# A change to a kernel

A Trainium2 kernel in raw Bass. Each change is traced through the code before it is run; then its result is given, and at the end why.

## The inputs

From the reference program:

~~~python
D_MODEL = 1024
BATCH = 1
SEQ = 512
DEPTH = 2
DEC_BATCH = 1
DEC_SEQ = 32
PAST_LEN = 256
CHUNK = 64
PLE_DIM = 256
EPS = 1e-6
GM_CHUNK = 128
GM_GROUPS = 8
GM_DIM = D_MODEL
GM_GDIM = GM_DIM // GM_GROUPS
SSM_HEADS = 16
SSM_HEAD_DIM = 64
SSM_DIM = SSM_HEADS * SSM_HEAD_DIM
SSM_GROUPS = 2
SSM_STATE = 128
SSM_CONV = 4
SSM_CONV_DIM = SSM_DIM + 2 * SSM_GROUPS * SSM_STATE
RET_HEADS = 8
RET_DK = 128
RET_DV = 256
RET_QK = RET_HEADS * RET_DK
RET_V = RET_HEADS * RET_DV
ROPE_BASE = 10000.0
D_FF = 2816
FFN_CONV = 3
IN0 = 2 * GM_DIM + SSM_DIM + SSM_CONV_DIM + SSM_HEADS
MIX0 = GM_DIM + SSM_DIM
IN1 = 2 * RET_QK + 2 * RET_V
SPLIT0 = (GM_DIM, 2 * GM_DIM, 2 * GM_DIM + SSM_DIM, 2 * GM_DIM + SSM_DIM + SSM_CONV_DIM)
SPLIT1 = (RET_QK, 2 * RET_QK, 2 * RET_QK + RET_V)
kernel_name = 'chunk_causal_gmlp_ssd_retention_convffn_step'
~~~

The reference program's inputs, by name, type and shape:

~~~text
x_prompt: float32 [1, 512, 1024]
x_sample: float32 [1, 32, 1024]
state_ssm_conv: float32 [1, 3, 1536]
state_ssm: float32 [1, 16, 64, 128]
state_ret: float32 [1, 8, 128, 256]
state_ffn_conv: float32 [2, 1, 2, 2816]
p_prompt: float32 [2, 1, 512, 256]
p_sample: float32 [2, 1, 32, 256]
norm_mix: float32 [2, 1024]
norm_ffn: float32 [2, 1024]
norm_ple: float32 [2, 1024]
norm_final: float32 [1024]
l0_w_in: float32 [1024, 4624]
gm_v_gain: float32 [1024]
gm_w_s: float32 [8, 128, 128]
gm_b_s: float32 [8, 128]
ssm_conv_w: float32 [4, 1536]
ssm_conv_b: float32 [1536]
ssm_dt_bias: float32 [16]
ssm_a_log: float32 [16]
ssm_d: float32 [16]
ssm_norm: float32 [1024]
l0_w_out: float32 [2048, 1024]
l1_w_in: float32 [1024, 6144]
ret_norm: float32 [2048]
l1_w_out: float32 [2048, 1024]
ffn_w_gate: float32 [2, 1024, 2816]
ffn_w_up: float32 [2, 1024, 2816]
ffn_conv_w: float32 [2, 3, 2816]
ffn_conv_b: float32 [2, 2816]
ffn_w_down: float32 [2, 2816, 1024]
ple_w_gate: float32 [2, 1024, 1024]
ple_w_proj: float32 [2, 256, 1024]
~~~

## The kernel

This version passes the check below. Parts that the changes do not touch are left out, as marked.

~~~python
import numpy as np
P = 128
TP, TS = 512, 32
T = TP + TS
HALF = 256
D = 1024
KD = D // P
D_FF = 2816
FT = D_FF // P
FFN_PARTS = (8, 8, 6)
GROUPS = 8
SH, SP_, SN = 16, 64, 128
XBC = (SH * SP_ + 2 * 2 * SN) // P
RH, RDK, RDV = 8, 128, 256
PAST = 256
CH = 128
NC = TP // CH
EPS = 1e-6
RING = 4
VT = (NC + 1) * P
# ... lines 21 to 49 left out
class At:
    def __init__(self, c, k=0, i=None):
        self.c, self.k, self.i = c, k, i
    def __add__(self, n):
        return At(self.c + n, self.k, self.i)
    def __mul__(self, n):
        return At(self.c * n, self.k * n, self.i)
    def div(self, n):
        assert self.k % n == 0
        return At(self.c // n, self.k // n, self.i)
    def mod(self, n):
        assert self.k % n == 0
        return self.c % n
    @property
    def v(self):
        return self.c if self.i is None or not self.k else self.i * self.k + self.c
# ... lines 66 to 77 left out
def build(nc, A, O):
# ... lines 79 to 81 left out
    F = mybir.dt.float32
# ... lines 83 to 99 left out
    with ctx:
        def sb(name, cols, dt=F):
            return ctx.enter_context(nc.sbuf_tensor(name, [P, cols], dt))
        sems = {}
        def sem(name):
            if name not in sems:
                sems[name] = ctx.enter_context(nc.semaphore(name))
            return sems[name]
# ... lines 108 to 113 left out
        arena = sb("arena", ARENA)
# ... lines 115 to 117 left out
        SLAB = 8 * P
# ... lines 119 to 124 left out
        ones = sb("ones", P)
        tri = sb("tri", P)
# ... lines 127 to 141 left out
        class Region:
            def __init__(self, at=0):
                self.at = at
            def take(self, n):
                v = arena[:, self.at:self.at + n]
                self.at += n
                assert self.at <= ARENA, self.at
                return v
        V_OVER = GROUPS * VT - KD * T
        bc_tok = arena[:, 0:512]
        NP_ = (NC + 1) * SH
        xbc = arena[:, V_OVER:V_OVER + XBC * T]
        r = Region(V_OVER)
        v_buf = r.take(3 * T)
        v_sq = r.take(2 * VT)
        gain_rows = r.take(D)
        p_a, p_b, p_c = (r.take(NP_) for _ in range(3))
        assert r.at <= V_OVER + XBC * T
        temps = V_OVER + XBC * T
        r = Region(temps)
        xpad = r.take(2 * (T + 6))
        conv = r.take(2 * (T + 3))
# ... lines 164 to 173 stand in the diff
        gpad = r.take(2 * (T + 4))
        facc = r.take(2 * (T + 2))
        fsg = r.take(2 * T)
        fsgr = r.take(2 * T)
        hid = r.take(2 * T)
        p_proj = r.take(KD * T)
        p_raw = p_proj[:, 0:2 * T]
        gate_t = r.take(2 * T)
        TABLES = r.at
        cos_q, sin_q, cos_k, sin_k = (r.take(T) for _ in range(4))
        dmat = r.take(RH * CH)
        qdec = r.take(RH * CH)
# ... lines 186 to 196 left out
        proj = ctx.enter_context(nc.psum_tensor("proj", [P, 4, 512], F))
        Q = ctx.enter_context(nc.psum_tensor("Q", [P, 4, 512], F))
# ... lines 199 to 212 left out
        def four(ap):
            return ap.rearrange("p (a b) -> p a b", a=4)
        def out_prompt(g, rows=P):
            q = g.mod(2)
            return proj[0:rows, 2 * q:2 * q + 2, 0:HALF]
        def out_sample(g, rows=P):
# ... lines 219 to 221 left out
        def nsem(kind):
            return sem("norm_" + kind)
# ... lines 224 to 257 left out
        def split_high(act, s):
# ... lines 259 to 262 left out
            nc.scalar.activation(w_hi[:, c:c + width], w_raw[:, c:c + width], ACT.Copy).then_inc(w_hi_done, 1)
# ... lines 264 to 278 left out
        def act_root(act, name):
            act.wait_ge(nsem("ms"), ncount(name, "ms", 1))
            nc.scalar.activation(rstd_root[:, 0:HALF], Q[:, 2, 0:HALF], ACT.Sqrt, bias=eps[:, 0:1], scale=1.0 / D)
            nc.scalar.activation(rstd_root[:, HALF:T], Q[:, 3, 0:HALF + TS], ACT.Sqrt, bias=eps[:, 0:1],
                                 scale=1.0 / D).then_inc(nsem("root"), 1)
# ... lines 284 to 292 left out
        def act_square(act, name, n, src):
# ... lines 294 to 296 left out
            nc.scalar.activation(sq[:, q * T:(q + 1) * T], src, ACT.Square).then_inc(nsem("sq"), 1)
# ... lines 298 to 325 left out
        block = ctx.enter_context(nc.Block())
        NORM = {"n_in": ("mix0", 0), "n_yb": ("ssm_norm", 1), "n_ffn0": ("ffn0", 0), "n_ple0": ("ple0", 0),
                "n_mix1": ("mix1", 1), "n_ffn1": ("ffn1", 1), "n_ple1": ("ple1", 1)}
        HID = (1, 0)
        Y_POOL = 3
# ... lines 331 to 345 stand in the diff
        def heads(eng, head, between, drain=None):
            head("heads_a", At(0), 0)
            with eng.Fori(0, 2) as i:
                head("heads_a", At(1, 2, i), 0)
                head("heads_a", At(2, 2, i), 0)
            between()
            for h in (5, 6, 7):
                head("heads_b", At(h), 5)
            if drain:
                drain()
        @block.sync
# ... lines 357 to 363 stand in the diff
                    slot = s.mod(RING)
                    if s.k or s.c >= RING:
                        sp.wait_ge(w_lo_done, (s + (1 - RING)).v)
# ... lines 367 to 373 stand in the diff
                    each(sp, ph.slabs, one)
            def store(dst, src):
                sp.dma_start(dst, src).then_inc(stored, 16)
            def first(n):
                sp.dma_start(w_raw[:, n * SLAB:(n + 1) * SLAB],
                             A["w_v"][n:n + 1, :, :].rearrange("a p w -> (a p) w")).then_inc(w_loaded[n], 16)
            first(0)
            sp.dma_start(vec[:, :], A["vec"]).then_inc(sem("vec_in"), 16)
            for k in range(1, KD, 2):
                sp.dma_start(x[:, k * T:(k + 1) * T], A["x"][:, k * T:(k + 1) * T]).then_inc(sem(f"x_in{k}"), 16)
                if k == 1:
                    first(1)
            load(ones[:, :], A["ones"])
# ... lines 387 to 389 left out
            sp.dma_start(gain_rows, A["gain_rows"]).then_inc(sem("gain_in"), 16)
            for dst, name in ((tri, "tri"), (head_rows, "head_rows"), (conv_state, "conv_state"),
                              (ffn_state, "ffn_state")):
                load(dst[:, :], A[name])
            for dst, name in ((w_spatial, "w_spatial"), (bs_pad, "bs_pad")):
                sp.dma_start(dst, A[name]).then_inc(sem("gm_in"), 16)
# ... lines 396 to 402 stand in the diff
            sp.wait_ge(sem("s_new"), 4 * (NC + 1))
            store(O["ssm_prompt"], s_prompt)
            store(O["ssm_sample"], s_sample)
            for name in ("down00", "gu01"):
                weights(name)
            for layer in range(2):
                if layer:
                    weights("heads_a")
                    weights("ret_a")
                    weights("heads_b")
                    weights("ret_b")
                    weights("gu10")
                    weights("down10")
# ... lines 416 to 421 left out
            sp.wait_ge(sem("f_tailed"), 2 * FT)
            store(O["ffn_tail"], ffn_tail[:, :])
            for k in range(Y_POOL, KD):
                sp.wait_ge(sem("y_out"), KD - Y_POOL + k - Y_POOL + 1)
                store(O["y"][:, k * T:(k + 1) * T], p_proj[:, k * T:(k + 1) * T])
            sp.wait_ge(stored, 16 * (4 + KD))
            sp.wait_ge(sem("gm_v_out"), 16)
        @block.gpsimd
        def _(pool):
            sub, mul = ALU.subtract, ALU.mult
            def phase(name, job=None, per=4, late=None):
                def one(n):
                    last = not n.k and n.c == late
                    if not last:
                        low_ahead(pool, PH[name], n)
                    if job:
                        job(n)
                    if last:
                        low_ahead(pool, PH[name], n)
# ... lines 441 to 449 left out
            nc.gpsimd.tensor_tensor(w_dt_lo[:, :], w_dt[:, :], w_dt_hi[:, :], sub).then_inc(sem("wdt_lo"), 1)
# ... lines 451 to 508 left out
        def _(act):
            def run(dst, src, f, signal=None, **kw):
                ins = nc.scalar.activation(dst, src, f, **kw)
                if signal:
                    ins.then_inc(sem(signal), 1)
                return ins
            def phase(name, job=None, per=4, peel=0, late=None):
                def one(n):
                    last = not n.k and n.c == late
                    if not last:
                        split_ahead(act, PH[name], n)
                    if job:
                        job(n)
                    if last:
                        split_ahead(act, PH[name], n)
# ... lines 524 to 536 left out
            for k in range(KD):
                act.wait_ge(sem(f"x_in{k}"), 16)
                run(part(op_hi[0], k, 0, T), part(x, k, 0, T), ACT.Copy, scale=col("mix0", k)).then_inc(nsem("hi"), 1)
# ... lines 540 to 567 left out
            def ya_high(g):
                act.wait_ge(sem("gm_ya"), 2 * g + 2)
                run(part(op_hi[1], g, 0, T), ya[:, (g % 2) * T:(g % 2 + 1) * T], ACT.Copy, "gm_hi")
            for n in range(KD):
# ... lines 572 to 576 left out
                if n == 1:
                    act.wait_ge(sem("gm_sum"), GROUPS)
                    run(ms_v, ms_v, ACT.Sqrt, "gm_root", bias=eps[:, 0:1], scale=1.0 / P)
                    act.wait_ge(consts_in, 16 * N_CONSTS)
                    run(a_row[:, :], head_rows[:, SH:2 * SH], ACT.Exp)
                    act.wait_ge(sem("dt_bias"), 1)
# ... lines 583 to 588 stand in the diff
                    run(dte, dte, ACT.Exp)
                    run(etot, etot, ACT.Exp, "decays")
                if n == 5:
                    act.wait_ge(sem("gm_vn"), GROUPS)
                    tok = v_tok[0:TS, :].rearrange("p (g e) -> p g e", g=GROUPS)
                    act.dma_start(O["gm_v"].rearrange("p (g e) -> p g e", g=GROUPS), tok[:, :, TP:VT])\
                        .then_inc(sem("gm_v_out"), 16)
                if n > U_FIRST:
                    ya_high(n - U_FIRST - 1)
            def conv_first(n):
# ... lines 599 to 601 left out
                act.wait_ge(tile_read, PH["xbc"].g0 + n + 1)
                run(conv[:, q * (T + 3):(q + 1) * (T + 3)], xpad[:, at:at + T + 3], ACT.Identity, "x_tap",
                    bias=col("ssm_b", n), scale=col("ssm_w", n))
            def conv_out(n):
                q = n % 2
                act.wait_ge(sem("x_steps"), n * 5 + 5)
                tail = xpad[:, q * (T + 6) + TP - TS:(q + 1) * (T + 6)].rearrange("p (a b) -> p a b", a=2)
                run(part(conv_tail, n, 0, 6, 6).rearrange("p (a b) -> p a b", a=2), tail[:, :, TS:TS + 3], ACT.Copy,
                    "conv_tailed")
# ... lines 611 to 616 stand in the diff
                conv_first(n)
                if n <= GROUPS - late:
# ... lines 619 to 631 stand in the diff
                act.wait_ge(sem("x_turned"), 3 * p + 3)
                q2 = Q[0:rows, 2, :]
                if rows == CH:
                    run(bc_tok[0:rows, :], q2, ACT.Copy, "x_copied")
                else:
# ... lines 637 to 660 stand in the diff
                chunk(p, TS if p == 0 else CH)
            def z_job(n):
                q = n.mod(2)
                act.wait_ge(tile_read, (n + (PH["z"].g0 + 1)).v)
                zb = z_buf[:, q * T:(q + 1) * T]
                run(zb, zb, ACT.Silu, "z_silu")
                act.wait_ge(sem("yb_made"), (n + 1).v)
                act_operand(act, "n_yb", n, part(xbc, n, 0, T))
# ... lines 669 to 676 left out
            for layer in range(2):
                if layer:
# ... lines 679 to 689 left out
                    def turn4(h):
                        act.wait_ge(sem("r_state"), (h * 5 + 5).v)
                        for name, src in (("ret_prompt", s_hist[:, (NC - 1) * RDV:]), ("ret_sample", s_out)):
                            dst = O[name][ds(h.v, 1), :, :].rearrange("a p e -> (a p) e") if h.k else O[name][h.c, :, :]
                            act.dma_start(dst, src).then_inc(sem("ret_stored"), 16)
# ... lines 695 to 743 left out
                for part_, nt in enumerate(FFN_PARTS):
                    gu = PH[f"gu{layer}{part_}"]
                    def gate_up(n, off=off, gu=gu):
                        t = n.div(2) + (off + layer * FT)
                        q = n.div(2).mod(2)
                        if n.mod(2) == 0:
# ... lines 750 to 752 left out
                            dst = part(ffn_tail, t, 0, 4, 4).rearrange("p (a b) -> p a b", a=2)
# ... lines 754 to 765 left out
                    if layer == 0 and part_ == 0:
                        act.wait_ge(stored, 16 * 3)
                        for dst, t_ in ((cos_q, "cos_q"), (sin_q, "sin_q"), (cos_k, "cos_k"), (sin_k, "sin_k"),
                                        (dmat, "dmat"), (qdec, "qdec")):
                            act.dma_start(dst, A[t_]).then_inc(sem("tables_in"), 16)
# ... lines 771 to 828 left out
        def _(pe):
            def mm(out, w, o, start=True, stop=True):
                return nc.tensor.matmul(out, w, o, start=start, stop=stop)
            def phase(name, ops, ready=None, per=4, hook=None, k0=0, start=0):
                ph = PH[name]
                def one(n):
                    slab(pe, ph, n, ops, ready, k0)
                    if hook and not n.k and n.c == 0:
                        hook()
# ... lines 838 to 854 left out
            def products(n, w, o, ks, first=False, last=False):
                slot, q = n % RING, n % 2
                for k in ks:
                    for half in range(2):
                        size = HALF if half == 0 else HALF + TS
                        at = k * T + half * HALF
                        ins = mm(proj[:, 2 * q + half, 0:size], w[:, slot * SLAB + k * P:slot * SLAB + (k + 1) * P],
                                 o[:, at:at + size], start=first and k == 0, stop=last and k == KD - 1)
                return ins
            def first_pair():
# ... lines 865 to 882 left out
                for k in range(KD):
                    pe.wait_ge(nsem("lo"), k + 1)
                    ins = products(0, w_hi, lo, (k,), last=True)
                ins.then_inc(tile_done, 1)
# ... lines 887 to 919 left out
            def spatial(g):
                pe.wait_ge(sem("gm_vn"), g + 1)
                if g >= 2:
                    pe.wait_ge(sem("gm_ya"), 2 * g - 2)
                q = 2 * (g % 2)
                bias = bs_pad[:, g * P:(g + 1) * P]
                for c in range(NC):
                    at = g * VT + c * P
                    mm(Q[:, q, c * CH:(c + 1) * CH], ones[:, :], bias, stop=False)
                    mm(Q[:, q, c * CH:(c + 1) * CH], v_tok[:, at:at + P], w_spatial[:, g * P:(g + 1) * P], start=False,
                       stop=True)
                mm(Q[:, q + 1, 0:TS], ones[:, :], bias[:, 0:TS], stop=False)
                mm(Q[:, q + 1, 0:TS], v_tok[:, g * VT + TP:(g + 1) * VT], w_spatial[:, g * P:g * P + TS],
                   start=False).then_inc(sem("gm_s"), 1)
            def cs_sums():
# ... lines 935 to 941 stand in the diff
                    v_turn(KD - 1)
                elif n == 1:
                    pe.wait_ge(tile_read, DT_GROUP + 1)
                    pe.wait_ge(sem("gm_sq"), KD - 1)
                    pe.wait_ge(sem("v_gained"), KD - 1)
                    for c in range(NC + 1):
                        rows = CH if c < NC else TS
                        last = nc.tensor.transpose(Q[0:rows, 0, c * SH:(c + 1) * SH], dt_t[0:SH, c * CH:c * CH + rows],
                                                   ident[0:SH, 0:SH])
                    last.then_inc(sem("dt_turned"), 1)
                if n == U_FIRST:
                    pe.wait_ge(sem("gm_mask"), 1)
# ... lines 954 to 959 stand in the diff
                    cs_sums()
            for n in range(XBC):
                slab(pe, PH["xbc"], At(n), 0)
                if KD - U_FIRST + n < GROUPS:
                    spatial(KD - U_FIRST + n)
            slab(pe, PH["outa"], At(0), 1, (sem("gm_lo"), 1))
            done = [KD]
            def between(tiles):
                for at in range(done[0], done[0] + tiles):
                    slab(pe, PH["outa"], At(at // KD), 1, ks=range(at % KD, at % KD + 1))
                done[0] += tiles
            def chunk(p, rows):
                c = NC if p == 0 else p - 1
                cols = lambda f: xbc[:, f * T + c * CH:f * T + c * CH + rows]
                state = s_sample if p == 0 else s_prompt
                hc = c * SH
# ... lines 976 to 984 stand in the diff
                if p:
                    pe.wait_ge(sem("s_new"), 4 * p)
                for g in range(2):
                    nc.tensor.transpose(Q[0:rows, 2, g * P:(g + 1) * P], cols(8 + g), ident[:, :])
# ... lines 989 to 1048 stand in the diff
            phase("z", 0)
            phase("outb", 1, (nsem("lo"), ncount("n_yb", "lo", 1)), hook=norm("n_yb"))
            for layer in range(2):
                if layer:
                    def turn1(h):
                        pe.wait_ge(sem("r_kq"), (h * 2 + 2).v)
                        pe.wait_ge(sem("r_mix"), (h * 4 + 1).v)
                        for c in range(NC):
                            t = slice(c * CH, (c + 1) * CH)
                            last = mm(Q[:, 0, t], k_t[:, t], q_t[:, t])
                        last.then_inc(sem("r_scores"), 1)
                        mm(Q[0:TS, 1, 0:TS], k_t[:, TP:T], q_t[:, TP:T])
# ... lines 1061 to 1075 left out
                    def turn3(h):
# ... lines 1077 to 1082 left out
                        mm(Q[:, 1, 0:RDV], k_tok[0:TS, NC * RDK:], rv_tok[0:TS, NC * RDV:]).then_inc(sem("r_kv"), 1)
                    def turn4(h):
# ... lines 1085 to 1092 left out
                        mm(out, qd[:, TP:T], s_in, start=False).then_inc(sem("r_y"), 1)
# ... lines 1094 to 1189 left out
            for half, (at, size, chunks) in enumerate(HALVES):
                cols = slice(chunks[0], chunks[-1] + 1)
# ... lines 1192 to 1195 left out
                mm(Q[:, half, cols], ident[:, :], zeros[:, cols], start=False).then_inc(sem("last_ms"), 1)
            for half, (at, size, chunks) in enumerate(HALVES):
                spread(half, chunks)
        def retention_dve(dve, scaled, add_to_x, group):
            add, sub, mul = ALU.add, ALU.subtract, ALU.mult
# ... lines 1201 to 1208 left out
            def turn1(h):
                over = lambda b: b.unsqueeze(1).broadcast_to([P, NC, CH])
                dve.wait_ge(sem("r_scores"), (h + 1).v)
                tt(four(sc[:, 0:TP]), four(Q[:, 0, :]), over(table(dmat, h)), mul).then_inc(sem("r_scd"), 1)
                tt(four(qd[:, 0:TP]), four(q_t[:, 0:TP]), over(table(qdec, h)), mul).then_inc(sem("r_scd"), 1)
# ... lines 1214 to 1221 left out
            def turn3(h):
# ... lines 1223 to 1225 left out
                for c in range(1, NC):
                    dve.wait_ge(sem("r_state"), (h * 5 + c).v)
                    stt(out=s_hist[:, c * RDV:(c + 1) * RDV], in0=s_hist[:, (c - 1) * RDV:c * RDV],
                        scalar=col("g_chunk", h), in1=Q[:, 2 + c // 2, (c % 2) * RDV:(c % 2 + 1) * RDV],
                        op0=mul, op1=add).then_inc(sem("r_state"), 1)
# ... lines 1231 to 1233 left out
            def turn4(h):
# ... lines 1235 to 1251 left out
                for c in range(NC + 1):
                    rows = CH if c < NC else TS
                    nc.vector.tensor_scalar(yn[0:rows, c * RDV:(c + 1) * RDV], y(c), mv[0:rows, 2 * c:2 * c + 1],
                                            sd[0:rows, c:c + 1], sub, mul).then_inc(sem("r_norm"), 1)
# ... lines 1256 to 1268 left out
            def rope(h, r_, g):
                m = h * 2 + r_
                dst, cos = ((k_t, cos_k), (q_t, cos_q))[r_]
                scaled(g, lambda c, w: rot[:, c:c + w])
                dve.wait_ge(tile_read, (g + 1).v)
                tt(dst, rot, cos, mul).then_inc(sem("r_rope"), 1)
                dve.wait_ge(sem("r_rope"), (m + 1).v)
                dve.wait_ge(sem("r_sin"), (m + 1).v)
                tt(dst, dst, rot_sw, add).then_inc(sem("r_kq"), 1)
# ... lines 1278 to 1309 left out
        def _(dve):
            add, sub, mul = ALU.add, ALU.subtract, ALU.mult
            tt = nc.vector.tensor_tensor
            stt = nc.vector.scalar_tensor_tensor
            def scaled(g, dst, signal=None, rows=P, factor=None, f_at=0):
# ... lines 1315 to 1319 left out
                tt(dst(TP, TS), out_sample(g, rows), by[0:rows, f_at + TP:f_at + T], mul).then_inc(tile_read, 1)
            def add_to_x(g, n):
                dve.wait_ge(tile_done, (g + 1).v)
                tt(two(part(x, n, 0, TP)), out_prompt(g), two(part(x, n, 0, TP)), add)
                tt(part(x, n, TP, TS), out_sample(g), part(x, n, TP, TS), add).then_inc(tile_read, 1)
# ... lines 1325 to 1342 left out
            for k in range(KD):
# ... lines 1344 to 1347 left out
                tt(ssq[:, :], ssq[:, :], sq[:, q * T:(q + 1) * T], add).then_inc(nsem("ssq"), 1)
# ... lines 1349 to 1379 left out
            def link(ins):
                steps[0] += 1
                ins.then_inc(sem("dt_steps"), 1)
# ... lines 1383 to 1386 left out
            def dt_bias():
# ... lines 1388 to 1392 left out
                tt(by_head(dt_b), by_head(dt_b), spread(head_rows[:, 0:SH]), add).then_inc(sem("dt_bias"), 1)
            def dt_softplus():
# ... lines 1395 to 1409 left out
                nc.vector.memset(da[64:128, n_:], 0.0).then_inc(sem("da_done"), 1)
            def dt_sums():
                dve.wait_ge(sem("cs_mm"), 1)
                link(nc.vector.tensor_copy(cs, Q[:, 2, 0:NP_]))
                nc.vector.tensor_copy(etot, Q[:, 2, 128:128 + NP_])
                tt(dte, Q[:, 2, 128:128 + NP_], cs, sub).then_inc(sem("cs_copied"), 1)
# ... lines 1416 to 1422 left out
            def ya_out(g):
# ... lines 1424 to 1429 left out
                tt(ya[:, at:at + TP], Q[:, q, :], part(u_g, g, 0, TP), mul).then_inc(sem("gm_ya"), 1)
                tt(ya[:, at + TP:at + T], Q[:, q + 1, 0:TS], part(u_g, g, TP, TS), mul).then_inc(sem("gm_ya"), 1)
# ... lines 1432 to 1466 left out
            for n in range(XBC):
# ... lines 1468 to 1479 left out
                dve.wait_ge(tile_read, (group("xbc", n) + 1).v)
                for tap in range(1, 4):
                    dve.wait_ge(sem("x_steps"), n * 5 + 1 + tap)
                    stt(out=acc, in0=xpad[:, at + tap:at + tap + T + 3], scalar=col("ssm_w", n + tap * XBC), in1=acc,
                        op0=mul, op1=add).then_inc(sem("x_steps"), 1)
                if late + n <= GROUPS:
                    ya_low(late + n - 1)
            add_to_x(group("outa", 0), At(0))
            dve.wait_ge(sem("decays"), 1)
            dve.wait_ge(sem("s_in_loaded"), 16)
            def chunk(p, rows):
                c = NC if p == 0 else p - 1
                state = s_sample if p == 0 else s_prompt
                heads3 = lambda b: b[0:rows, :].rearrange("p (h q) -> p h q", q=SP_)
                per_head = lambda b, h0, nh, rows: b[0:rows, c * SH + h0:c * SH + h0 + nh].unsqueeze(2)\
# ... lines 1495 to 1548 stand in the diff
                        y = xbc[:, f * T + c * CH:f * T + c * CH + rows]
# ... lines 1550 to 1560 stand in the diff
                chunk(p, TS if p == 0 else CH)
            dve.wait_ge(sem("y_stored"), 2 * (NC + 1))
            def z_body(n):
                q = n.mod(2)
                zb = z_buf[:, q * T:(q + 1) * T]
                scaled(group("z", n), lambda c, w: zb[:, c:c + w])
                dve.wait_ge(sem("z_silu"), (n + 1).v)
                tt(part(xbc, n, 0, T), part(xbc, n, 0, T), zb, mul).then_inc(sem("yb_made"), 1)
                dve_operand(dve, "n_yb", n, part(xbc, n, 0, T))
            each(dve, KD, z_body)
            dve_rstd(dve, "n_yb")
            def outb_body(n):
                scaled(group("outb", n), lambda c, w: z_buf[:, c:c + w])
                dve.wait_ge(tile_read, (group("outb", n) + 1).v)
                tt(part(x, n, 0, T), part(x, n, 0, T), z_buf[:, 0:T], add).then_inc(sem("outb_added"), 1)
                dve_operand(dve, "n_ffn0", n, part(x, n, 0, T))
            each(dve, KD, outb_body)
            for layer in range(2):
# ... lines 1579 to 1586 left out
                for part_, nt in enumerate(FFN_PARTS):
                    gu = f"gu{layer}{part_}"
                    def gate_up(n, off=off, gu=gu):
                        t = n.div(2) + (off + layer * FT)
                        q = n.div(2).mod(2)
                        if n.mod(2) == 0:
# ... lines 1593 to 1602 left out
                            for tap in range(3):
                                dve.wait_ge(sem("f_steps"), (t * 5 + (2 + tap)).v)
                                src = gpad[:, at + tap:at + tap + T + 2]
                                w = col(f"fw{layer}", t + (tap - layer) * FT)
                                if tap == 0:
                                    dve.wait_ge(tile_read, (group(gu, n) + 1).v)
                                    ins = nc.vector.tensor_scalar(acc, src, w, col(f"fb{layer}", t + -layer * FT), mul, add)
                                else:
                                    ins = stt(out=acc, in0=src, scalar=w, in1=acc, op0=mul, op1=add)
                                ins.then_inc(sem("f_steps"), 1)
# ... lines 1613 to 1649 left out
                def gate_body(n):
# ... lines 1651 to 1658 left out
                    tt(part(x, n, 0, T), part(x, n, 0, T), gt, add).then_inc(sem("gate_added"), 1)
# ... lines 1660 to 1665 left out
            def last_out(half):
                lo, size, _ = HALVES[half]
# ... lines 1668 to 1670 left out
            def last_add(half):
                lo, size, _ = HALVES[half]
# ... lines 1673 to 1677 left out
                tt(xt, xt, gt, add).then_inc(sem("last_added"), 1)
            def last_rstd(half):
                _, _, chunks = HALVES[half]
# ... lines 1681 to 1683 left out
            def outputs(half, tiles):
                lo, size, _ = HALVES[half]
# ... lines 1686 to 1694 left out
            lo, size, _ = HALVES[1]
# ... lines 1696 to 1701 left out
def kernel(**inputs):
# ... lines 1703 to 1728 left out
    for layer in range(2):
        off = 0
        for part, nt in enumerate(FFN_PARTS):
            cols = slice(off * P, (off + nt) * P)
# ... lines 1733 to 1751 left out
    scale = f32(RDK) ** f32(-0.5)
# ... lines 1753 to 1769 left out
    rows = np.concatenate([a["ssm_dt_bias"], a["ssm_a_log"]])
# ... lines 1771 to 1783 left out
    O = {n: nc.dram_tensor("out_" + n, s, mybir.dt.float32, kind="ExternalOutput").ap() for n, s in outs.items()}
# ... lines 1785 to 1794 left out
~~~

## The check

Each version is built for the chip and then run in the instruction-level simulator with its race detector on. The run must end, and the outputs must be finite and agree with the reference within bounds. A version can fail by a data race, a semaphore race, a deadlock, NaN or inf, wrong values, a read of memory that it has not written, or a refusal by the build. The simulator fills memory that was never written with NaN and refuses most reads of bytes that still belong to an earlier tile.

## Change 1, to the kernel above

~~~diff
--- before.py
+++ after.py
@@ -164,10 +164,12 @@
         w_spatial, bs_pad = r.take(D), r.take(D)
         dt_t = r.take(T)
         r = Region(temps)
-        x_tok, xs, xsd, mix, _ = (r.take(n) for n in (D, D, D, 2 * 512, D))
+        x_tok, xs, xsd, mix = (r.take(n) for n in (D, D, D, 4 * 512))
         z_buf = arena[:, temps:temps + 2 * T]
         s_prompt, s_sample = r.take(D), r.take(D)
         (dt_b, da, cs, ecs, dte, etot, p_d) = (r.take(NP_) for _ in range(7))
+        cs_t = v_sq[0:SH, 0:T]
+        cs_rows = nc.dram_tensor("cs_rows", (SH, T), F, kind="Internal").ap()
         ms_v = ssq[:, 0:(NC + 1) * GROUPS]
         ya = sq
         r = Region()
@@ -331,15 +333,16 @@
         LAST_TILE = KD - 1
         HALVES = ((0, HALF, (0, 1)), (HALF, HALF + TS, (2, 3, 4)))
         U_FIRST = 4
+        DECAY_AT = 6
         V_RAW = 3
         V_TURNED = {5: (2, 3), 6: (4,), 7: (5, 6)}
         V_SQUARED = ((), (), (0,), (), (1,), (2, 3), (4,), (5, 6))
         V_GAINED = ((), (), (), (0,), (1,), (2, 3), (4,), (5,))
         WARM = 8
         V_SCALED = {1: (0, 1, 2), 3: (3, 4, 5), 4: (6, 7)}
-        SSD_PIECES = ((1, 1, 5, 2, 2),) * NC + ((1, 1, 5, 2, 3),)
-        SSD_MIXED = ((), (2,), (3,), (5,), (6,))
-        SSD_END = ((1,), (), (4,), (), (7,))
+        SSD_PIECES = ((3, 1, 2, 5),) * NC + ((3, 1, 2, 6),)
+        SSD_MIXED = ((), (), (3,), (), (6,))
+        SSD_END = ((1,), (2,), (4,), (5,), (7,))
         LAYER = ("n_ffn0", "n_ffn1")
         PLE = ("n_ple0", "n_ple1")
         N_CONSTS = 6
@@ -357,7 +360,7 @@
         def _(sp):
             def load(dst, src):
                 sp.dma_start(dst, src).then_inc(consts_in, 16)
-            def weights(name, done=0):
+            def weights(name, done=0, only=None):
                 ph = PH[name]
                 def one(n):
                     s = n + ph.s0
@@ -367,7 +370,9 @@
                     src = A["w_" + ph.name][ds(n.v, 1), :, :] if n.k else A["w_" + ph.name][n.c:n.c + 1, :, :]
                     sp.dma_start(w_raw[:, slot * SLAB:slot * SLAB + ph.width],
                                  src.rearrange("a p w -> (a p) w")).then_inc(w_loaded[slot], 16)
-                if done:
+                if only is not None:
+                    one(At(only))
+                elif done:
                     for n in range(done, ph.slabs):
                         one(At(n))
                 else:
@@ -396,7 +401,27 @@
             sp.dma_start(s_sample, A["ssm_state"]).then_inc(sem("s_in_loaded"), 16)
             weights("v", RING)
             weights("u")
-            for name in ("xbc", "outa", "z", "outb", "gu00"):
+            weights("xbc")
+            sp.wait_ge(sem("cs_kept"), 16)
+            sp.wait_ge(sem("gm_ya"), 2 * GROUPS)
+            def rows_in(p, b):
+                c, rows = (NC, TS) if p == 0 else (p - 1, CH)
+                if p:
+                    sp.wait_ge(sem("y_mm"), 4 * p - 3 + b)
+                dst = four(mix[:, b * 512:(b + 1) * 512])[0:rows, :, 0:rows]
+                src = cs_rows[4 * b:4 * b + 4, c * CH:c * CH + rows].unsqueeze(0).broadcast_to([rows, 4, rows])
+                sp.dma_start(dst, src).then_inc(sem(f"rows_in{b}"), 16)
+            for b in range(4):
+                rows_in(0, b)
+            weights("outa")
+            weights("z", only=0)
+            for p in range(NC + 1):
+                if p < NC:
+                    for b in range(4):
+                        rows_in(p + 1, b)
+                for n in SSD_MIXED[p] + SSD_END[p]:
+                    weights("z", only=n)
+            for name in ("outb", "gu00"):
                 weights(name)
             sp.wait_ge(sem("conv_tailed"), XBC)
             store(O["conv_tail"], conv_tail[:, :])
@@ -583,6 +608,13 @@
                     run(p_a, dt_b, ACT.Abs, "dt_abs")
                     act.wait_ge(sem("dt_abs"), 1)
                     run(p_b, p_a, ACT.Exp, "dt_exp", scale=-1.0)
+                if n == U_FIRST:
+                    act.wait_ge(sem("cs_mm"), 1)
+                    run(cs_t[:, 0:TP], Q[0:SH, 3, :], ACT.Copy, "cs_turned")
+                    act.wait_ge(sem("cs_copied"), 1)
+                    run(cs_t[:, TP:T], Q[0:SH, 2, 256:256 + TS], ACT.Copy, "cs_turned")
+                    act.wait_ge(sem("cs_turned"), 2)
+                    act.dma_start(cs_rows, cs_t).then_inc(sem("cs_kept"), 16)
                 if n == 5:
                     act.wait_ge(sem("cs_copied"), 1)
                     run(ecs, cs, ACT.Exp)
@@ -611,6 +643,19 @@
                 at = q * (T + 3)
                 run(part(xbc, n, 0, TP), conv[:, at:at + TP], ACT.Silu)
                 run(part(xbc, n, TP, TS), conv[:, at + TP + 3:at + T + 3], ACT.Silu, "x_silu")
+            def decay(p, b):
+                c, rows = (NC, TS) if p == 0 else (p - 1, CH)
+                m = four(mix[0:rows, b * 512:(b + 1) * 512])[:, :, 0:rows]
+                act.wait_ge(sem(f"rows_in{b}"), 16 * (p + 1))
+                if not p:
+                    act.wait_ge(sem("cs_copied"), 1)
+                for j in range(4):
+                    h = c * SH + 4 * b + j
+                    ins = run(m[:, j, :], m[:, j, :], ACT.Relu, bias=cs[0:rows, h:h + 1], scale=-1.0)
+                ins.then_inc(sem("gaps"), 1)
+                act.wait_ge(sem("gaps"), 4 * p + b + 1)
+                run(m, m, ACT.Exp, "decayed", scale=-1.0)
+            act.wait_ge(sem("cs_kept"), 16)
             late = KD - U_FIRST
             for n in range(XBC):
                 split_ahead(act, PH["xbc"], At(n))
@@ -619,13 +664,16 @@
                     ya_high(late - 1 + n)
                 if n:
                     conv_out(n - 1)
+                if n == DECAY_AT:
+                    for b in range(4):
+                        decay(0, b)
             conv_out(XBC - 1)
             split_ahead(act, PH["outa"], At(0))
             def chunk(p, rows):
                 c = NC if p == 0 else p - 1
                 act.wait_ge(sem("x_turned"), 3 * p + 1)
                 if p:
-                    act.wait_ge(sem("xs_done"), p)
+                    act.wait_ge(sem("y_turned"), 2 * p)
                 run(x_tok[0:rows, 0:512], Q[0:rows, 0, :], ACT.Copy, "x_copied")
                 act.wait_ge(sem("x_turned"), 3 * p + 2)
                 run(x_tok[0:rows, 512:D], Q[0:rows, 1, :], ACT.Copy, "x_copied")
@@ -637,24 +685,14 @@
                     run(bc_tok[0:rows, 0:256], q2[:, 0:256], ACT.Copy)
                     run(two(bc_tok[0:rows, 256:512])[:, :, 0:rows], two(q2[:, 256:512])[:, :, 0:rows], ACT.Copy,
                         "x_copied")
-                for b in range(4):
-                    m = four(mix[0:rows, (b % 2) * 512:(b % 2 + 1) * 512])[:, :, 0:rows]
-                    if b % 2 == 0:
-                        act.wait_ge(sem("cs_rows"), 4 * p + b + 1)
-                        if p or b:
-                            act.wait_ge(sem("y_mm"), 4 * p + b - 1)
-                        for j in range(4):
-                            h = c * SH + 4 * b + j
-                            ins = run(m[:, j, :], Q[0:rows, 3, j * P:j * P + rows], ACT.Relu,
-                                      bias=cs[0:rows, h:h + 1], scale=-1.0)
-                        ins.then_inc(sem("gaps_act"), 1)
-                        act.wait_ge(sem("gaps_act"), 2 * p + b // 2 + 1)
-                        run(m, m, ACT.Exp, "decayed", scale=-1.0)
-                    else:
-                        act.wait_ge(sem("gaps_dve"), 2 * p + b // 2 + 1)
-                        run(m, m, ACT.Exp, "decayed")
+                if p:
+                    decay(p, 2)
+                    decay(p, 3)
                 for n in SSD_MIXED[p]:
                     split_ahead(act, PH["outa"], At(n))
+                if p < NC:
+                    decay(p + 1, 0)
+                    decay(p + 1, 1)
                 for n in SSD_END[p]:
                     split_ahead(act, PH["outa"], At(n))
             for p in range(NC + 1):
@@ -935,7 +973,10 @@
                 pe.wait_ge(sem("da_done"), 1)
                 mm(Q[:, 2, 0:NP_], tri[:, :], da)
                 mm(Q[:, 2, 128:128 + NC * SH], ones[:, :], da[:, 0:NC * SH])
-                mm(Q[:, 2, 128 + NC * SH:128 + NP_], ones[0:TS, :], da[0:TS, NC * SH:NP_]).then_inc(sem("cs_mm"), 1)
+                mm(Q[:, 2, 128 + NC * SH:128 + NP_], ones[0:TS, :], da[0:TS, NC * SH:NP_])
+                for c in range(NC):
+                    mm(Q[0:SH, 3, c * CH:(c + 1) * CH], da[:, c * SH:(c + 1) * SH], tri[:, :])
+                mm(Q[0:SH, 2, 256:256 + TS], da[0:TS, NC * SH:NP_], tri[0:TS, 0:TS]).then_inc(sem("cs_mm"), 1)
             for n in range(KD):
                 slab(pe, PH["u"], At(n), 0)
                 if n == 0:
@@ -954,6 +995,7 @@
                     pe.wait_ge(sem("v_padded"), 2)
                 if n == U_FIRST + 1:
                     pe.wait_ge(sem("cs_copied"), 1)
+                    pe.wait_ge(sem("cs_turned"), 2)
                 if n >= U_FIRST:
                     spatial(n - U_FIRST)
                 if n == U_FIRST:
@@ -976,9 +1018,9 @@
                 if p == 0:
                     pe.wait_ge(sem("x_silu"), XBC)
                     pe.wait_ge(sem("gm_ya"), 2 * GROUPS)
-                else:
-                    pe.wait_ge(sem("y_stored"), 2 * p)
                 for half in range(2):
+                    if p:
+                        pe.wait_ge(sem("y_stored"), 2 * p - 1 + half)
                     for f in range(4):
                         last = nc.tensor.transpose(Q[0:rows, half, f * P:(f + 1) * P], cols(4 * half + f), ident[:, :])
                     last.then_inc(sem("x_turned"), 1)
@@ -989,60 +1031,41 @@
                 for g in range(2):
                     last = mm(Q[0:rows, 2, 256 + g * P:256 + g * P + rows], cols(8 + g), cols(10 + g))
                 last.then_inc(sem("x_turned"), 1)
-                def rows_of_cs(b):
-                    if b == 1:
-                        pe.wait_ge(sem("x_copied"), 3 * p + 3)
-                    elif b == 2:
-                        pe.wait_ge(sem("gaps_act"), 2 * p + 1)
-                    elif b == 3:
-                        pe.wait_ge(sem("gaps_dve"), 2 * p + 1)
-                    bank = 3 - b % 2
-                    for j in range(4):
-                        h = hc + 4 * b + j
-                        last = mm(Q[0:rows, bank, j * P:j * P + rows], da[0:rows, h:h + 1].broadcast_to([rows, rows]),
-                                  tri[0:rows, 0:rows])
-                    last.then_inc(sem("cs_rows"), 1)
+                def from_state(g):
+                    mm(Q[0:rows, 2 + g, :], cols(10 + g), state[:, g * 512:(g + 1) * 512]).then_inc(sem("y_off"), 1)
                 def diagonal(b):
                     pe.wait_ge(sem("mixed"), 4 * p + b + 1)
-                    if b == 0:
-                        pe.wait_ge(sem("x_copied"), 3 * p + 2)
                     for j in range(4):
                         h = 4 * b + j
-                        m = mix[0:rows, (b % 2) * 512 + j * P:(b % 2) * 512 + j * P + rows]
-                        last = mm(Q[0:rows, b // 2, (h % 8) * SP_:(h % 8 + 1) * SP_], m,
-                                  xs[0:rows, h * SP_:(h + 1) * SP_])
+                        last = mm(Q[0:rows, b // 2, (h % 8) * SP_:(h % 8 + 1) * SP_],
+                                  mix[0:rows, b * 512 + j * P:b * 512 + j * P + rows], xs[0:rows, h * SP_:(h + 1) * SP_])
                     last.then_inc(sem("y_mm"), 1)
-                rows_of_cs(0)
-                rows_of_cs(1)
-                between(SSD_PIECES[p][0])
-                rows_of_cs(2)
-                rows_of_cs(3)
-                between(SSD_PIECES[p][1])
-                diagonal(0)
-                diagonal(1)
-                between(SSD_PIECES[p][2])
-                diagonal(2)
-                diagonal(3)
-                pe.wait_ge(sem("gaps_act"), 2 * p + 2)
-                pe.wait_ge(sem("gaps_dve"), 2 * p + 2)
+                def to_state(g):
+                    pe.wait_ge(sem("y_scaled"), 2 * p + 2 - g)
+                    mm(Q[:, 2 + g, :], bc_tok[0:rows, g * P:(g + 1) * P], xsd[0:rows, g * 512:(g + 1) * 512])\
+                        .then_inc(sem("st_mm"), 1)
                 pe.wait_ge(sem("s_zero"), 1)
                 pe.wait_ge(sem("s_in_loaded"), 16)
-                for g in range(2):
-                    mm(Q[0:rows, 2 + g, :], cols(10 + g), state[:, g * 512:(g + 1) * 512]).then_inc(sem("y_off"), 1)
+                from_state(1)
+                between(SSD_PIECES[p][0])
+                pe.wait_ge(sem("x_copied"), 3 * p + 3)
+                from_state(0)
+                between(SSD_PIECES[p][1])
+                pe.wait_ge(sem("xs_done"), p + 1)
+                for b in range(4):
+                    diagonal(b)
+                between(SSD_PIECES[p][2])
                 pe.wait_ge(sem("xsd_done"), p + 1)
-                for g in range(2):
-                    pe.wait_ge(sem("y_scaled"), 2 * p + g + 1)
-                    mm(Q[:, 2 + g, :], bc_tok[0:rows, g * P:(g + 1) * P], xsd[0:rows, g * 512:(g + 1) * 512])\
-                        .then_inc(sem("st_mm"), 1)
-                between(SSD_PIECES[p][3])
+                to_state(1)
+                to_state(0)
                 for half in range(2):
                     pe.wait_ge(sem("y_sum"), 2 * p + half + 1)
                     for f in range(4):
                         last = nc.tensor.transpose(Q[:, half, f * P:f * P + rows],
-                                                   xs[0:rows, (4 * half + f) * P:(4 * half + f + 1) * P],
+                                                   x_tok[0:rows, (4 * half + f) * P:(4 * half + f + 1) * P],
                                                    ident[0:rows, 0:rows])
                     last.then_inc(sem("y_turned"), 1)
-                between(SSD_PIECES[p][4])
+                between(SSD_PIECES[p][3])
             for p in range(NC + 1):
                 chunk(p, TS if p == 0 else CH)
             assert done[0] == KD * KD
@@ -1495,54 +1518,48 @@
                     .broadcast_to([rows, nh, SP_])
                 dve.wait_ge(sem("x_copied"), 3 * p + 2)
                 if p:
-                    dve.wait_ge(sem("y_turned"), 2 * p)
+                    dve.wait_ge(sem("y_mm"), 4 * p)
                 tt(heads3(xs), heads3(x_tok), per_head(dt_b, 0, SH, rows), mul).then_inc(sem("xs_done"), 1)
                 dve.wait_ge(sem("x_copied"), 3 * p + 3)
                 cb = two(bc_tok[0:rows, 256:512])[:, :, 0:rows]
                 tt(cb, cb, tri[0:rows, 0:rows].unsqueeze(1).broadcast_to([rows, 2, rows]), mul)\
                     .then_inc(sem("cb_masked"), 1)
-                def segments(b):
-                    dve.wait_ge(sem("cs_rows"), 4 * p + b + 1)
-                    if p or b >= 2:
-                        dve.wait_ge(sem("y_mm"), 4 * p + b - 1)
-                    for j in range(4):
-                        h = c * SH + 4 * b + j
-                        at = 512 + j * P
-                        ins = nc.vector.tensor_scalar(mix[0:rows, at:at + rows], Q[0:rows, 2, j * P:j * P + rows],
-                                                      cs[0:rows, h:h + 1], 0.0, sub, ALU.min)
-                    ins.then_inc(sem("gaps_dve"), 1)
                 def mixed(b):
                     dve.wait_ge(sem("decayed"), 4 * p + b + 1)
                     dve.wait_ge(sem("cb_masked"), p + 1)
-                    m = four(mix[0:rows, (b % 2) * 512:(b % 2 + 1) * 512])[:, :, 0:rows]
+                    m = four(mix[0:rows, b * 512:(b + 1) * 512])[:, :, 0:rows]
                     cb = bc_tok[0:rows, 256 + (b // 2) * P:256 + (b // 2) * P + rows]
                     tt(m, m, cb.unsqueeze(1).broadcast_to([rows, 4, rows]), mul).then_inc(sem("mixed"), 1)
-                segments(1)
+                def off_scaled(g):
+                    dve.wait_ge(sem("y_off"), 2 * p + 2 - g)
+                    dve.wait_ge(sem("xs_done"), p + 1)
+                    tt(heads3(x_tok[:, g * 512:(g + 1) * 512]), Q[0:rows, 2 + g, :].rearrange("p (h q) -> p h q", q=SP_),
+                       per_head(ecs, 8 * g, 8, rows), mul).then_inc(sem("y_scaled"), 1)
                 mixed(0)
                 mixed(1)
-                segments(3)
+                off_scaled(1)
+                off_scaled(0)
                 mixed(2)
                 mixed(3)
                 if p:
                     dve.wait_ge(sem("st_mm"), 2 * p)
-                dve.wait_ge(sem("xs_done"), p + 1)
                 tt(heads3(xsd), heads3(xs), per_head(dte, 0, SH, rows), mul).then_inc(sem("xsd_done"), 1)
                 for n in SSD_MIXED[p]:
                     add_to_x(group("outa", n), At(n))
-                dve.wait_ge(sem("y_mm"), 4 * p + 4)
-                dve.wait_ge(sem("xsd_done"), p + 1)
+                dve.wait_ge(sem("y_scaled"), 2 * p + 2)
                 for g in range(2):
+                    dve.wait_ge(sem("y_mm"), 4 * p + 2 * g + 2)
+                    tt(x_tok[0:rows, g * 512:(g + 1) * 512], Q[0:rows, g, :], x_tok[0:rows, g * 512:(g + 1) * 512], add)\
+                        .then_inc(sem("y_sum"), 1)
+                for g in (1, 0):
+                    s3 = state[:, g * 512:(g + 1) * 512].rearrange("p (h q) -> p h q", q=SP_)
+                    dve.wait_ge(sem("y_off"), 2 * p + 2 - g)
+                    tt(s3, s3, per_head(etot, 8 * g, 8, P), mul).then_inc(sem("s_new"), 1)
+                for g in (1, 0):
+                    dve.wait_ge(sem("st_mm"), 2 * p + 2 - g)
+                    dve.wait_ge(sem("s_new"), 4 * p + 2 - g)
                     half = slice(g * 512, (g + 1) * 512)
-                    dve.wait_ge(sem("y_off"), 2 * p + g + 1)
-                    tt(heads3(xs[:, half]), Q[0:rows, 2 + g, :].rearrange("p (h q) -> p h q", q=SP_),
-                       per_head(ecs, 8 * g, 8, rows), mul).then_inc(sem("y_scaled"), 1)
-                for g in range(2):
-                    half = slice(g * 512, (g + 1) * 512)
-                    dve.wait_ge(sem("y_scaled"), 2 * p + g + 1)
-                    tt(xs[0:rows, half], Q[0:rows, g, :], xs[0:rows, half], add).then_inc(sem("y_sum"), 1)
-                for g in range(2):
-                    s3 = state[:, g * 512:(g + 1) * 512].rearrange("p (h q) -> p h q", q=SP_)
-                    tt(s3, s3, per_head(etot, 8 * g, 8, P), mul).then_inc(sem("s_new"), 1)
+                    tt(state[:, half], Q[:, 2 + g, :], state[:, half], add).then_inc(sem("s_new"), 1)
                 for half in range(2):
                     dve.wait_ge(sem("y_turned"), 2 * p + half + 1)
                     for f in range(4 * half, 4 * half + 4):
@@ -1550,11 +1567,6 @@
                         ins = stt(out=y, in0=y, scalar=col("ssm_d", f), in1=Q[:, half, (f % 4) * P:(f % 4) * P + rows],
                                   op0=mul, op1=add)
                     ins.then_inc(sem("y_stored"), 1)
-                for g in range(2):
-                    dve.wait_ge(sem("st_mm"), 2 * p + g + 1)
-                    dve.wait_ge(sem("s_new"), 4 * p + g + 1)
-                    half = slice(g * 512, (g + 1) * 512)
-                    tt(state[:, half], Q[:, 2 + g, :], state[:, half], add).then_inc(sem("s_new"), 1)
                 for n in SSD_END[p]:
                     add_to_x(group("outa", n), At(n))
             for p in range(NC + 1):
~~~

### Trace

1. Hunks in order.
- Arena: `mix` becomes 4*512 columns, taking the dropped `_`. `cs_t` aliases `v_sq[0:SH, 0:T]`; `cs_rows` is a DRAM scratch tensor (16, 544).
- Constants: `DECAY_AT = 6` and new `SSD_*` lists.
- SP: `weights(only=)`; `rows_in` DMAs into `mix`; z loads interleaved with them.
- ACT: copies transposed sums from Q banks 3 and 2 to `cs_t`, stores them, and runs `decay(p, b)` early.
- PE: five extra matmuls in `cs_sums`, a `cs_turned` wait, finer `y_stored` waits, chunk reordered with g=1 before g=0.
- DVE: `segments` dropped; off-state terms go to `x_tok`; y and state updates reordered.

2. Space: before, D+D+D+1024+D = 5120 columns; after, 3*1024+2048 = 5120. `s_prompt` and later tiles keep their addresses. `mix` sits at temps+3072..5120. Beneath it: xpad 0..1100, conv 1100..2194, w_spatial 2194..3218, bs_pad 3218..4242, dt_t 4242..4786. Does the early DMA overwrite live data? xpad and conv are clear of it. SP waits `gm_ya` for 16, which needs `gm_s` from `spatial(7)`, so w_spatial and bs_pad have been read. dt_t was read by the transposes ahead of that on PE. No live byte is hit.

3. `cs_t` lies in v_sq, hence inside xbc. ACT waits `gm_sum` for GROUPS at n=1, before writing `cs_t` at n=4; the line that reads v_sq for that sum is left out. xbc is written by `conv_out`, after ACT's `act.wait_ge(sem("cs_kept"), 16)`. The source has therefore been drained. `cs_turned` reaches 2 before the DMA, so all 16x544 values are written.

4. New PSUM use. Bank 3 gets `Q[0:SH, 3, c*128..]`; bank 2 columns 256..287 get the sample sums. DVE reads bank 2 after `cs_mm`; ACT reads bank 3 at that time and touches bank 2 only after `cs_copied`, which DVE's last bank-2 read increments. The Trainium skill's PSUM page makes even two reads of one bank and quadrant a collision; that wait prevents it. PE next uses banks 2 and 3 in `spatial(1)`, after `cs_copied` and `cs_turned` 2. Each matmul is its own group, so start flags clearing bits lose no partial sum. The values agree: `da.T @ tri` is the transpose of `tri.T @ da`.

5. Can ACT at n=4 block its own producer? `cs_mm` needs u slab 4, spatial(0) and `da_done`. ACT issued `dt_exp` and the root earlier. `cs_copied` comes from DVE `dt_sums`; the place of that call is left out, but ACT previously waited on it at n=5 ahead of `ya_high(0)`. Nothing printed forms a cycle.

6. ACT at xbc n=6 waits `rows_in{b}` for 16. SP must first issue xbc 0..11; slab 11 waits for xbc 7's low part. It also needs `gm_ya` 16, already waited for by `ya_high(7)` at n=4. The distance of `split_ahead` is left out; one slab suffices here.

7. Is SP able to reach `rows_in(1, b)`? It first issues outa 0..7 and z0. By `(s + (1 - RING))`, z0 needs the low part of outa 4, while ACT has called only `split_ahead(outa, 0)` when it blocks in `decay(1, 0)`. Distance 4 works; distance 3 would deadlock. Printed evidence favours 4: the first four slabs are preloaded, the ring holds four, and the call indices coincide with finished tiles. At distance 4, z1 needs split 1 (end of chunk 0), which needs `rows_in(1, 0..1)`, issued before z1. A middle trip: z2 needs split 2, after `rows_in(2, 0..1)`. At chunk 4, split 6 needs z2 and split 7 needs z3, issued in SP trips 1 and 2. This order is consistent, with the hidden distance the remaining doubt.

8. Row DMA counts: `rows_in(p, b)` waits `y_mm` 4p-3+b, exactly diagonal b of chunk p-1 (4(p-1)+b+1). That diagonal came after `decay(p-1, b)`, which saw the previous 16 increments. So each `rows_in{b}` has one DMA in flight, and 16*(p+1) means all landed. Decay order is 0..3, then 4,5, then 6,7, then 8,9: `gaps` and `decayed` equal 4p+b+1 each time. Relu gives max(cs - row, 0), exp(-that), the former ACT formula.

9. PE pieces: 8 + 4*11 + 12 = 64. Tile counts after chunks: 19, 30, 41, 52, 64. DVE's `add_to_x(3)` in chunk 2 needs 32; the first piece reaches 33. Tile 6 in chunk 4 needs 56; 52+3+1 = 56, before `y_sum`. Slot reuse: outa 5 starts at 40, last piece of chunk 2, after outa 3 was added; outa 7 starts at 56 after outa 5 in END[3]. These orders hold.

10. Bank handover in chunk p. Half 0 transposes wait `y_stored` 2p-1, half 1 waits 2p: the matching DVE reads of banks 0 and 1. Banks 2 and 3 wait `s_new` 4p. `from_state(1)` takes bank 3; `from_state(0)` takes bank 2 after `x_copied` 3p+3. `y_off` 2p+1 is g=1 and 2p+2 is g=0, matching `2 * p + 2 - g`. `to_state` waits the corresponding `y_scaled`, `st_mm` follows the same reversed order, and `s_new` 4p+1, 4p+2 gate the adds. Chunk 0 starts after `gm_ya` 16; chunk 4 uses 17 and 18 correctly.

11. `x_tok` now holds y. Before off_scaled overwrites it, DVE waits `xs_done` p+1, covering the same-engine read; the sum waits `y_scaled` 2p+2. ACT refills after `y_turned` 2p. The removed `xs_done` wait before xsd is covered by off_scaled. xs rewriting waits `y_mm` 4p; the preceding xsd read is ordered through `xsd_done`, PE and `y_turned`. State scaling waits `y_off`, so PE has read the old state.

12. Operands: the DMA broadcast repeats its DRAM source, not its destination, with a contiguous last dim. Each VectorE instruction has at most one PSUM input. Final z-buffer reuse still waits `y_stored` 10.

13. No fault follows from the printed lines. The riskiest new access is the DMA refill of `mix` for the next chunk; `sp.wait_ge(sem("y_mm"), 4 * p - 3 + b)` closes it. The main residual risk is the interleaved loading in step 7 with its hidden distance. The version is expected to pass.

Verdict before the run: it passes the check (chance of passing: 80 in 100).

### Result

The version passed the check.

## Why change 1 passed

A near version failed with a data race:

~~~text
RaceCondition: Single-core race (core 0)
WRITE(arena) without proper synchronization with prior op READ(arena) that updates cs_kept to 16, but this WRITE only waited on cs_kept >= 0. The prior op is SDMA packets on HWDGE queue of SP (qSPDynamicHW) engines 0,1,2,3,4,5,6,7,8,9,10,11,12,13,14,15 (#43 on engine 0).
Prior Instruction I-145 :  SP DMACopy wait:S[cs_turned]>=2 out=[dt.float32@cs_rows_set:[[544, 16], [1, 544]]] in=[dt.float32@arena_set+2400:[[15200, 16], [1, 544]]] queue=qSPDynamicHW mode=Copy oob_is_err=True cce_op=AluOpType.bypass single_packet=False ant_dge_precooked=True  update:S[cs_kept]+=16
[cut]
~~~

From that version to this one:

~~~diff
--- before.py
+++ after.py
@@ -403,6 +403,4 @@
             weights("u")
             weights("xbc")
-            sp.wait_ge(sem("cs_turned"), 2)
-            sp.dma_start(cs_rows, cs_t).then_inc(sem("cs_kept"), 16)
             sp.wait_ge(sem("cs_kept"), 16)
             sp.wait_ge(sem("gm_ya"), 2 * GROUPS)
@@ -616,4 +614,6 @@
                     act.wait_ge(sem("cs_copied"), 1)
                     run(cs_t[:, TP:T], Q[0:SH, 2, 256:256 + TS], ACT.Copy, "cs_turned")
+                    act.wait_ge(sem("cs_turned"), 2)
+                    act.dma_start(cs_rows, cs_t).then_inc(sem("cs_kept"), 16)
                 if n == 5:
                     act.wait_ge(sem("cs_copied"), 1)
@@ -656,4 +656,5 @@
                 act.wait_ge(sem("gaps"), 4 * p + b + 1)
                 run(m, m, ACT.Exp, "decayed", scale=-1.0)
+            act.wait_ge(sem("cs_kept"), 16)
             late = KD - U_FIRST
             for n in range(XBC):
~~~

The easiest place to break is the scratch `cs_t = v_sq[0:SH, 0:T]`. `V_OVER` is 768 and `v_buf` takes 1632 columns, so `cs_t` starts at arena column 2400, the offset in the message. `xbc` also starts at 768, and 2400 - 768 = 3 * 544, so `cs_t` is exactly tile 3 of `xbc` on 16 partitions. ACT later writes that tile with `run(part(xbc, n, 0, TP), conv[:, at:at + TP], ACT.Silu)`.

The near version issued the DMA from SP after `weights("xbc")`. Only SP printed a wait on its completion. The message names that DMA's read of the arena and a later write that waited only for `cs_kept >= 0`. The writer is cut off; likely it is ACT's Silu of tile 3, which runs at loop index 4, before the first `decay` at 6.

This version issues the DMA from ACT after `cs_turned` 2 and puts `act.wait_ge(sem("cs_kept"), 16)` ahead of the `xbc` loop, so no ACT write to tile 3 can overtake the read. The rule is in the message and agrees with the Trainium skill's DMA page: only the full 16 shows that the data has landed. Issue from ACT does not by itself order completion.

The trace in hindsight. Step 3 decided it: it found `cs_t` inside `xbc` and closed the overwrite with `act.wait_ge(sem("cs_kept"), 16)`, the line whose absence the near run exposed. Step 13 called the refill of `mix` the riskiest access; that one is also closed, by `sp.wait_ge(sem("y_mm"), 4 * p - 3 + b)`.

Steps 3 and 5 rested on left-out reads and call places, and step 7 inferred a distance of 4 for `split_ahead`. The pass settles that the interleaved loads do not deadlock in the simulator, so the distance of 3 which step 7 showed to deadlock is excluded. It settles nothing about a chip.

To carry over. When a DMA reads scratch that aliases a buffer written later, work out which tile it overlaps and check that the engine writing that tile waits for the DMA's full completion count; a wait on another engine helps only if it is passed on before that write.
